# A change to a kernel

A Trainium2 kernel in Tile for eight cores. Each change is traced through the code before it is run; then its result is given, and at the end why.

## The inputs

From the reference program:

~~~python
D_MODEL = 2048
BATCH = 1
SEQ = 512
DEPTH = 1
A_HEADS = 16
A_KV_HEADS = 4
A_HEAD_DIM = 64
A_GROUP = A_HEADS // A_KV_HEADS
WINDOW = 128
A_BLOCK = 128
A_Q_WIDTH = A_HEADS * A_HEAD_DIM
A_KV_WIDTH = A_KV_HEADS * A_HEAD_DIM
N_BUCKETS = 32
MAX_DISTANCE = 128
B_HEADS = 4
B_KEY_DIM = 128
B_VAL_DIM = 256
B_QK_WIDTH = B_HEADS * B_KEY_DIM
B_V_WIDTH = B_HEADS * B_VAL_DIM
B_GATE_RANK = 16
B_GATE_TAU = 16.0
B_CHUNK = 64
D_FF = -(-(8 * D_MODEL) // (3 * 256)) * 256
EPS = 1e-6
NEG_INF = -1e30
IN_SPLITS = (A_Q_WIDTH, A_KV_WIDTH, A_KV_WIDTH,
             B_QK_WIDTH, B_QK_WIDTH, B_V_WIDTH, B_GATE_RANK, B_V_WIDTH,
             D_MODEL, D_MODEL)
IN_WIDTH = sum(IN_SPLITS)
kernel_name = "hybrid_swa_sink_gla_gated_merge"
_drawn_inputs = setup_float32
def setup_float32(seed: int = 0) -> dict:
    key = jax.random.key(0)
    ks = jax.random.split(key, 20)
    L = DEPTH
    def w(k, shape, fan_in):
        return jax.random.normal(k, shape, jnp.float32) * (fan_in ** -0.5)
    def gain(k, shape):
        return 1.0 + 0.02 * jax.random.normal(k, shape, jnp.float32)
    return {
        "x": jax.random.normal(ks[0], (BATCH, SEQ, D_MODEL), jnp.float32),
        "norm_mix_g": gain(ks[1], (L, D_MODEL)),
        "w_in": w(ks[2], (L, D_MODEL, IN_WIDTH), D_MODEL),
        "sinks": 0.5 * jax.random.normal(ks[3], (L, A_HEADS), jnp.float32),
        "rel_bias": 0.5 * jax.random.normal(ks[4], (N_BUCKETS, A_HEADS), jnp.float32),
        "w_gate_up": w(ks[5], (L, B_GATE_RANK, B_QK_WIDTH), B_GATE_RANK),
        "b_gate": 0.1 * jax.random.normal(ks[6], (L, B_QK_WIDTH), jnp.float32),
        "gla_norm_g": gain(ks[7], (L, B_VAL_DIM)),
        "w_proj_a": w(ks[8], (L, A_Q_WIDTH, D_MODEL), A_Q_WIDTH),
        "w_proj_b": w(ks[9], (L, B_V_WIDTH, D_MODEL), B_V_WIDTH),
        "w_out": w(ks[10], (L, D_MODEL, D_MODEL), D_MODEL),
        "norm_ffn_g": gain(ks[11], (L, D_MODEL)),
        "w_ffn_gate": w(ks[12], (L, D_MODEL, D_FF), D_MODEL),
        "w_ffn_up": w(ks[13], (L, D_MODEL, D_FF), D_MODEL),
        "w_ffn_down": w(ks[14], (L, D_FF, D_MODEL), D_FF),
        "norm_final_g": gain(ks[15], (D_MODEL,)),
    }
def setup_float32(seed=0):
    import zlib
    import numpy as np
    out = dict(_drawn_inputs(seed))
    spreads = {}
    factors = {'norm_mix_g': 3.677,
     'sinks': 64.0,
     'b_gate': 3.666,
     'gla_norm_g': 8.0,
     'norm_ffn_g': 12.559,
     'norm_final_g': 7.537}
    for name, (base, spread) in spreads.items():
        noise = np.random.default_rng([zlib.crc32(name.encode()), seed]).standard_normal(out[name].shape)
        drawn = base * np.exp(spread * noise) if base else spread * noise
        out[name] = __import__('jax').numpy.asarray(drawn.astype(out[name].dtype))
    for name, factor in factors.items():
        out[name] = (out[name] * factor).astype(out[name].dtype)
    return out
def setup_inputs():
    return {k: jnp.asarray(v).astype(jnp.bfloat16) for k, v in setup_float32(0).items()}
~~~

## The kernel

This version passes the check below.

~~~python
import math
import ml_dtypes
import numpy as np
import concourse.bass as bass
from concourse import mybir
BF = mybir.dt.bfloat16
F32 = mybir.dt.float32
I32 = mybir.dt.int32
ACT = mybir.ActivationFunctionType
ALU = mybir.AluOpType
AX = mybir.AxisListType
GROUPS = [list(range(8))]
EPS = 1e-6
NEG = -1e30
C_QA, C_KV, C_QK, C_VB, C_GL, C_OG, C_GA, C_GB = 0, 1024, 1536, 2560, 3584, 3600, 4624, 6672
def input_shard_spec():
    cores = ("core_a", "core_b", "hbm")
    return {
        "w_proj_a": (None, None, cores),
        "w_proj_b": (None, None, cores),
        "w_out": (None, None, cores),
        "w_ffn_gate": (None, None, cores),
        "w_ffn_up": (None, None, cores),
        "w_ffn_down": (None, None, cores),
        "norm_ffn_g": (None, cores),
        "norm_final_g": (cores,),
        "rel_bias": (None, cores),
        "sinks": (None, cores),
    }
def _bias_table():
    t = np.zeros((33, 384), np.float32)
    t[32, :] = NEG
    for i in range(128, 256):
        d = 255 - i
        if d < 16:
            b = d
        else:
            v = np.log(np.float32(d) / np.float32(16)) / np.float32(math.log(8.0)) * np.float32(16)
            b = min(16 + int(v), 31)
        t[32, i] = 0.0
        t[b, i] = 1.0
    return t.astype(ml_dtypes.bfloat16)
def _const_bf16():
    t = np.zeros((128, 193), np.float32)
    t[:, 0:128] = np.eye(128)
    p = np.arange(128)[:, None] % 64
    t[:, 128:192] = (p <= np.arange(64)[None, :])
    t[:, 192] = 1.0
    return t.astype(ml_dtypes.bfloat16)
def _const_f32():
    t = np.zeros((128, 192), np.float32)
    t[:, 0:128] = np.eye(128)
    t[:, 128:192] = (np.arange(128)[:, None] % 64 == np.arange(64)[None, :])
    return t
def _pair_select():
    t = np.zeros((8, 8, 128), np.float32)
    for c in range(8):
        t[c, (c // 2) * 2, :] = 1.0
        t[c, (c // 2) * 2 + 1, :] = 1.0
    return t
class Arena:
    TOP = 192 * 1024
    def __init__(self, pool):
        self.pool, self.placed = pool, []
    def tile(self, shape, dtype, name, first, last):
        n = int(np.prod(shape[1:])) * (4 if dtype == F32 else 2)
        n = (n + 31) // 32 * 32
        clash = sorted((o, o + s) for o, s, f, l in self.placed if not (l < first or last < f))
        if first >= 3:
            at = self.TOP - n
            for lo, hi in sorted(clash, key=lambda c: -c[1]):
                if at >= hi:
                    break
                at = min(at, lo - n)
        else:
            at = 0
            for lo, hi in clash:
                if at + n <= lo:
                    break
                at = max(at, hi)
        assert 0 <= at and at + n <= self.TOP, (name, at, n)
        return self._put(at, n, shape, dtype, name, first, last)
    def high(self, shape, dtype, name, first, last):
        n = int(np.prod(shape[1:])) * (4 if dtype == F32 else 2)
        return self._put(self.TOP - n, n, shape, dtype, name, first, last)
    def _put(self, at, n, shape, dtype, name, first, last):
        assert all(f > last or l < first or o >= at + n or o + m <= at for o, m, f, l in self.placed), name
        self.placed.append((at, n, first, last))
        return self.pool.tile(list(shape), dtype, name=name, tag=name, offset=at)
class Weave:
    def __init__(self):
        self.sides = []
    def add(self, gen, wait):
        self.sides.append([gen, wait])
    def tick(self, cost):
        for s in list(self.sides):
            s[1] -= cost
            while s[1] <= 0:
                try:
                    s[1] += next(s[0])
                except StopIteration:
                    self.sides.remove(s)
                    break
    def drain(self):
        while self.sides:
            self.tick(1.0)
def kernel(tc, ins, outs):
    nc = tc.nc
    E = mybir.EngineType
    with (
        tc.sbuf_pool(name="arena", bufs=1) as arena_pool,
        tc.sbuf_pool(name="tmp", bufs=2) as tmp,
        tc.psum_pool(name="psum", bufs=1) as psum,
        tc.tile_pool(name="scratch", bufs=1, space=bass.MemoryType.DRAM) as dram,
        tc.manual_schedule(engines={E.PE, E.Activation, E.DVE, E.Pool, E.SP}),
    ):
        _body(tc, nc, ins, outs, Arena(arena_pool), tmp, psum, dram)
def _body(tc, nc, ins, outs, arena, tmp, psum, dram):
    V, S, G, T = nc.vector, nc.scalar, nc.gpsimd, nc.tensor
    SYNC = mybir.DependencyInfo(mybir.DependencyClass.Sync, mybir.DependencyReason.DATA)
    def at(shape, dtype, name, first=0, last=9):
        return arena.tile(shape, dtype, name, first, last)
    def mm_ps(shape=(128, 512)):
        return psum.tile(list(shape), F32, name="mm", tag="mm", bufs=3)
    def aux(shape=(128, 512), dtype=F32):
        return psum.tile(list(shape), dtype, name="aux", tag="aux", bufs=5)
    def load(dst, src, after=None, eng=None):
        i = (eng or nc.sync).dma_start(out=dst, in_=src)
        if after is not None:
            tc.add_manual_dep(i.ins, after.ins.name, SYNC, reason="weight prefetch window")
        return i
    x = ins["x"][0]
    w_in = ins["w_in"][0]
    def w_cols(lo, n, k0=0, k1=16):
        return w_in[k0 * 128 : k1 * 128, bass.ds(lo, n)].rearrange("(k p) f -> p k f", p=128)
    cb = at([128, 193], BF, "cb")
    cf = at([128, 192], F32, "cf")
    cols = at([128, 16], F32, "cols")
    cols2 = at([128, 4], F32, "cols2")
    gfin = at([128, 256], BF, "gfin")
    epsc = at([128, 1], F32, "epsc")
    onec = at([128, 1], F32, "onec")
    mhalf = at([128, 2], F32, "mhalf")
    hres = at([128, 4, 256], F32, "hres")
    xres = at([128, 4, 256], BF, "xres", 0, 4)
    sga = at([128, 2, 512], BF, "sga", 0, 3)
    sgb = at([128, 2, 512], BF, "sgb", 0, 3)
    wo = at([128, 16, 256], BF, "wo", 0, 4)
    wpa = at([128, 8, 256], BF, "wpa", 0, 3)
    wpb = at([128, 8, 256], BF, "wpb", 0, 3)
    r_ya = at([128, 8, 512], BF, "r_ya", 0, 3)
    r_ob = at([128, 8, 512], BF, "r_ob", 0, 3)
    wgu = arena.high([128, 16, 1408], BF, "wgu", 0, 6)
    ident = cb[:, 0:128]
    ident_f = cf[:, 0:128]
    rows = at([16, 128], BF, "rows", 0, 0)
    rows2 = at([4, 128], BF, "rows2", 0, 0)
    xs = at([128, 1024], BF, "xs", 0, 0)
    sq_junk = at([128, 1024], BF, "sq_junk", 0, 0)
    relb = at([33, 2], BF, "relb", 0, 0)
    onehot = at([33, 384], BF, "onehot", 0, 0)
    warm = at([128, 512], BF, "warm", 0, 0)
    w1 = at([128, 16, 128], BF, "w1", 0, 0)
    w2 = at([128, 16, 80], BF, "w2", 0, 0)
    xch = [at([128, 4, 512], BF, f"xc{c}", 0, 0) for c in range(4)]
    sink_bc = at([128, 2], BF, "sink_bc", 0, 2)
    nsink = at([128, 2], F32, "nsink", 0, 2)
    wgup = at([80, 128], BF, "wgup", 0, 2)
    psel = at([8, 128], F32, "psel", 0, 2)
    xT = at([128, 16, 512], BF, "xT", 0, 2)
    r_rs = at([128, 8, 64], F32, "r_rs", 0, 2)
    r_qk = at([128, 8, 512], BF, "r_qk", 0, 2)
    r_kv = at([64, 8, 512], BF, "r_kv", 0, 2)
    r_sq = at([8, 512], F32, "r_sq", 0, 2)
    w3 = at([128, 16, 128], BF, "w3", 0, 1.5)
    w4 = at([128, 16, 128], BF, "w4", 0, 1.5)
    bias_m = at([128, 2, 256], BF, "bias_m", 0, 2)
    t2 = at([80, 512], BF, "t2", 0, 2)
    rst = at([128, 8, 64], F32, "rst", 0, 2)
    qz = at([128, 2, 512], BF, "qz", 0, 2)
    vpad = at([128, 4, 192], BF, "vpad", 0, 2)
    kz = at([128, 4, 2, 128], BF, "kz", 0, 2)
    ab = at([128, 4, 128], BF, "ab", 0, 2)
    rbc = r_rs[:].rearrange("p r t -> p (r t)")
    inl = nc.inline_tensor
    tbl_bf, tbl_f, tbl_oh, tbl_ps = (
        inl(_const_bf16(), "tbl_bf"),
        inl(_const_f32(), "tbl_f32"),
        inl(_bias_table(), "tbl_onehot"),
        inl(_pair_select(), "tbl_pair"),
    )
    V.memset(warm[:], 0.0)
    V.memset(epsc[:], EPS)
    V.memset(onec[:], 1.0)
    V.memset(mhalf[:], -0.5)
    V.memset(relb[:], 1.0)
    V.memset(rst[:], 1.0)
    V.memset(rst[:, :, 0:1], 0.0)
    V.memset(qz[64:128, 0, :], 0.0)
    V.memset(qz[0:64, 1, :], 0.0)
    V.memset(vpad[:], 0.0)
    V.memset(kz[:], 0.0)
    V.memset(ab[:], 0.0)
    load(cb[:], tbl_bf[:, :], eng=S)
    load(rows[:], ins["norm_mix_g"][0].rearrange("(k p) -> k p", p=128), eng=S)
    S.preload_act_table_set("natural_log_exp_and_others")
    def x_load(c):
        load(xch[c][:], x[:, c * 512 : (c + 1) * 512].rearrange("(t p) d -> p t d", p=128))
    x_load(0)
    load(relb[0:32, :], ins["rel_bias"][:, :], eng=G)
    load(onehot[:], tbl_oh[:, :], eng=G)
    pid = nc.partition_id()
    head = pid // 2
    load(w1[:], w_cols(C_QK + pid * 128, 128))
    x_load(1)
    x_load(2)
    load(w2[:, :, 0:64], w_cols(C_KV + pid * 64, 64))
    load(w2[:, :, 64:80], w_cols(C_GL, 16))
    x_load(3)
    load(w3[:], w_cols(C_QA + pid * 128, 128))
    load(w4[:], w_cols(C_VB + pid * 128, 128))
    load(xs[0:64, :], x[bass.ds(pid * 64, 64), 0:1024], eng=G)
    load(xs[64:128, :], x[bass.ds(pid * 64, 64), 1024:2048], eng=G)
    load(cf[:], tbl_f[:, :], eng=G)
    load(rows2[0:2, :], ins["norm_ffn_g"][0].rearrange("(k p) -> k p", p=128), eng=G)
    load(rows2[2:3, :], ins["gla_norm_g"][0:1, bass.ds((pid % 2) * 128, 128)], eng=G)
    load(rows2[3:4, :], ins["b_gate"][0:1, bass.ds(head * 128, 128)], eng=G)
    load(wgup[64:80, :], ins["w_gate_up"][0, :, bass.ds(head * 128, 128)], eng=G)
    load(sink_bc[:], ins["sinks"][0:1, :].to_broadcast([128, 2]), eng=G)
    load(psel[:], tbl_ps[bass.ds(pid, 1), :, :].rearrange("a r m -> (a r) m"), eng=G)
    wv = Weave()
    MM512, MM256 = 0.263, 0.131
    with tc.collective(
        replica_groups=GROUPS, shared_outs=[r_rs[:], r_qk[:], r_kv[:], r_sq[:], r_ya[:], r_ob[:]], sems=6
    ) as cc:
        s_rs, s_qk, s_kv, s_sq, s_ya, s_ob = cc.sems
        def gather(sem, dst, src, pat, **kw):
            inc = cc.remote_dma_broadcast_einops(dst, src, remote_sem=sem, repeat=pat, **kw)
            cc.wait_inc(sem, inc, acquire=[dst])
        pw = aux()
        for i in range(9):
            T.matmul(pw[:], lhsT=warm[:, 0:128], rhs=warm[:], start=True, stop=True)
        pc = aux([128, 16], BF)
        T.transpose(pc[:], rows[:], cb[0:16, 0:16])
        V.tensor_copy(cols[:], pc[:])
        ps1, ps2 = mm_ps(), mm_ps()
        pts = {}
        bias_d = dram.tile([2, 128, 384], BF, name="bias_d")
        bias_b = at([128, 2, 384], BF, "bias_b", 0, 0)
        ssx = at([128, 1], F32, "ssx", 0, 0)
        lnx = at([128, 64], F32, "lnx", 0, 0)
        rsl = at([128, 64], F32, "rsl", 0, 0)
        def x_transpose(k):
            c, j = divmod(k, 4)
            pts[k] = aux([128, 512], BF)
            for t in range(4):
                T.transpose(pts[k][:, t * 128 : (t + 1) * 128], xch[c][:, t, j * 128 : (j + 1) * 128], ident)
            if k % 2 == 0:
                V.tensor_scalar(xT[:, k, :], pts[k][:], cols[:, k : k + 1], None, ALU.mult)
            else:
                S.activation(xT[:, k, :], pts[k][:], ACT.Copy, scale=cols[:, k : k + 1])
        def x_rms_a():
            S.activation(sq_junk[:], xs[:], ACT.Square, accum_out=ssx[:])
        def x_rms_b():
            prs = aux([128, 64])
            T.matmul(prs[:], lhsT=ssx[:].to_broadcast([128, 128]), rhs=cf[:, 128:192], start=True, stop=True)
            S.activation(lnx[:], prs[:], ACT.Ln, bias=epsc[:], scale=1.0 / 2048)
            S.activation(rsl[:], lnx[:], ACT.Exp, scale=-0.5)
            gather(s_rs, r_rs[:], rsl[:], "R p c -> S p R c")
        def small_cols():
            pc2 = aux([128, 4], BF)
            T.transpose(pc2[:], rows2[:], cb[0:4, 0:4])
            V.tensor_copy(cols2[:], pc2[:])
            V.tensor_scalar(nsink[:], sink_bc[:], -1.0, None, ALU.mult)
        def bias_table():
            for j in range(2):
                pb = aux([128, 384])
                T.matmul(pb[:], lhsT=relb[:, j : j + 1].to_broadcast([33, 128]), rhs=onehot[:], start=True, stop=True)
                V.tensor_copy(bias_b[:, j, :], pb[:])
            load(bias_d[:].rearrange("h p i -> p h i"), bias_b[:])
            bd = bias_d[:]
            skew = bass.AP(bd.tensor, bd.offset + 127, [[383, 128], [128 * 384, 2], [1, 256]])
            load(bias_m[:], skew)
        def stay_warm(n):
            for _ in range(n):
                T.matmul(pw[:], lhsT=warm[:, 0:128], rhs=warm[:], start=True, stop=True)
        def first_mm(ps, w, c):
            for k in range(4 * c, 4 * c + 4):
                T.matmul(ps, lhsT=w[:, k, :], rhs=xT[:, k, :], start=k == 0, stop=k == 15)
        def x_chunk(c):
            for k in range(4 * c, 4 * c + 4):
                x_transpose(k)
        x_chunk(0)
        stay_warm(7)
        bias_table()
        first_mm(ps1[:], w1, 0)
        stay_warm(2)
        x_chunk(1)
        first_mm(ps1[:], w1, 1)
        x_chunk(2)
        x_rms_a()
        first_mm(ps1[:], w1, 2)
        for c in range(3):
            first_mm(ps2[0:80, :], w2, c)
        x_rms_b()
        x_chunk(3)
        small_cols()
        first_mm(ps2[0:80, :], w2, 3)
        first_mm(ps1[:], w1, 3)
        t1 = at([128, 512], BF, "t1", 1, 2)
        V.tensor_mul(t2[:], ps2[0:80, :], rbc[0:80, :])
        gather(s_kv, r_kv[:], t2[0:64, :], "R p c -> S p R c")
        V.tensor_mul(t1[:], ps1[:], rbc)
        gather(s_qk, r_qk[:], t1[:], "R p c -> S p R c")
        w5 = at([128, 16, 128], BF, "w5", 1, 2)
        wga = at([128, 16, 256], BF, "wga", 1, 2)
        wgb = at([128, 16, 256], BF, "wgb", 1.7, 2)
        ks = at([128, 512], BF, "ks", 1, 2)
        vs = at([64, 512], BF, "vs", 1, 2)
        ya = at([128, 512], BF, "ya", 1, 2)
        def attention():
            st = {}
            def scores(b):
                k0, w = (0, 128) if b == 0 else ((b - 1) * 128, 256)
                ps = aux([128, 2, w])
                T.matmul(ps[:], lhsT=ident, rhs=bias_m[:, :, 256 - w : 256], start=True, stop=False)
                for j in range(2):
                    T.matmul(
                        ps[:, j, :],
                        lhsT=qz[:, j, b * 128 : b * 128 + 128],
                        rhs=ks[:, k0 : k0 + w],
                        start=False,
                        stop=j == 1,
                    )
                nm = tmp.tile([128, 2], F32, name="nm")
                es = tmp.tile([128, 2], F32, name="es")
                den = tmp.tile([128, 2], F32, name="den")
                p = tmp.tile([128, 2, 256], BF, name="p")
                V.tensor_reduce(nm[:], ps[:], AX.X, ALU.max, negate=True)
                V.tensor_tensor(nm[:], nm[:], nsink[:], ALU.min)
                V.tensor_tensor(es[:], nm[:], nsink[:], ALU.subtract)
                for j in range(2):
                    S.activation(
                        p[:, j, 0:w], ps[:, j, :], ACT.Exp, bias=nm[:, j : j + 1], accum_out=den[:, j : j + 1]
                    )
                S.activation(es[:], es[:], ACT.Exp)
                st[b] = (p, es, den)
            def finish(b):
                p, es, den = st[b]
                nk = 1 if b == 0 else 2
                w = nk * 128
                V.tensor_add(den[:], den[:], es[:])
                V.reciprocal(den[:], den[:])
                for j in range(2):
                    V.tensor_scalar(p[:, j, 0:w], p[:, j, 0:w], den[:, j : j + 1], None, ALU.mult)
            def context(b):
                p, es, den = st[b]
                nk = 1 if b == 0 else 2
                pt = aux([128, 2 * nk, 128], BF)
                for j in range(2):
                    for n in range(nk):
                        T.transpose(pt[:, j * nk + n, :], p[:, j, n * 128 : (n + 1) * 128], ident)
                pT = tmp.tile([128, 4, 128], BF, name="pT")
                S.activation(pT[:, 0 : 2 * nk, :], pt[:], ACT.Copy)
                return pT
            def values(b, pT):
                nk = 1 if b == 0 else 2
                k0 = 0 if b == 0 else b - 1
                po = aux([128, 128])
                for j in range(2):
                    for n in range(nk):
                        T.matmul(
                            po[:],
                            lhsT=vpad[:, k0 + n, 64 * (1 - j) : 64 * (1 - j) + 128],
                            rhs=pT[:, j * nk + n, :],
                            start=j == 0 and n == 0,
                            stop=j == 1 and n == nk - 1,
                        )
                S.activation(ya[:, b * 128 : b * 128 + 128], po[:], ACT.Copy)
            yield 2.2
            scores(0)
            yield 1.3
            scores(1)
            yield 1.3
            finish(0)
            yield 1.2
            for b in range(4):
                pT = context(b)
                if b < 2:
                    scores(b + 2)
                yield 1.2
                values(b, pT)
                if b < 3:
                    finish(b + 1)
                    yield 1.5
            yield 0.8
            gather(s_ya, r_ya[:], ya[:], "R p c -> S p R c")
        f5 = lambda n: at([128, 512], F32, n, 1, 2)
        h5 = lambda n: at([128, 512], BF, n, 1, 2)
        ga_, gr_, gc_, eb = f5("ga_"), f5("gr_"), f5("gc_"), f5("eb")
        enl = at([128, 2, 512], F32, "enl", 1, 2)
        enb, ebl = enl[:, 0, :], enl[:, 1, :]
        og, opre = f5("og"), enl[:, 0, :]
        rg, sg = gr_, ga_
        qd, kd, kst, vT, osq, ob = h5("qd"), h5("kd"), h5("kst"), h5("vT"), h5("osq"), h5("ob")
        nbg = at([128, 1], F32, "nbg", 1, 2)
        dec = at([128, 8], F32, "dec", 1, 2)
        vt = at([128, 4, 128], BF, "vt", 1, 2)
        stf = enl[:].rearrange("p a (b v) -> p (a b) v", v=128)
        stb = at([128, 8, 128], BF, "stb", 1, 2)
        sqs = eb[0:1, :]
        def gla_decay():
            bg = cols2[:, 3:4]
            V.tensor_scalar(nbg[:], bg, -1.0, None, ALU.mult)
            pz = aux()
            T.matmul(pz[:], lhsT=wgup[64:80, :], rhs=t2[64:80, :], start=True, stop=True)
            S.activation(ga_[:], pz[:], ACT.Abs, bias=bg)
            S.activation(gr_[:], pz[:], ACT.Relu, bias=nbg[:], scale=-1.0)
            S.activation(ga_[:], ga_[:], ACT.Exp, scale=-1.0)
            S.activation(ga_[:], ga_[:], ACT.Ln, bias=onec[:])
            yield 1.5
            kvh = r_kv[:, bass.ds(head, 1), :].rearrange("p a t -> p (a t)")
            V.tensor_copy(ks[0:64, :], kvh)
            V.tensor_copy(ks[64:128, :], kvh)
            V.tensor_copy(vs[:], r_kv[:, bass.ds(head + 4, 1), :].rearrange("p a t -> p (a t)"))
            yield 1.6
            V.tensor_add(gr_[:], gr_[:], ga_[:])
            V.tensor_tensor_scan(gc_[:], rst[:].rearrange("p a b -> p (a b)"), gr_[:], 0.0, ALU.mult, ALU.add)
            gcc = gc_[:].rearrange("p (n c) -> p n c", c=64)
            glast = gcc[:, :, 63:64]
            V.tensor_tensor(
                ebl.rearrange("p (n c) -> p n c", c=64), gcc, glast.to_broadcast([128, 8, 64]), ALU.subtract
            )
            S.activation(eb[:], gc_[:], ACT.Exp, scale=-1.0 / 16)
            S.activation(enb, gc_[:], ACT.Exp, scale=1.0 / 16)
            S.activation(ebl, ebl, ACT.Exp, scale=1.0 / 16)
            S.activation(dec[:], glast.rearrange("p n a -> p (n a)"), ACT.Exp, scale=-1.0 / 16)
            yield 0.6
            pv = aux([128, 4, 64], BF)
            for b in range(4):
                T.transpose(pv[:, b, :], vs[:, b * 128 : (b + 1) * 128], cb[0:64, 0:64])
            S.activation(vpad[:, :, 64:128], pv[:], ACT.Copy)
            yield 2.4
            qv = r_qk[:, bass.ds(head, 1), :].rearrange("p a t -> p (a t)")
            kv = r_qk[:, bass.ds(head + 4, 1), :].rearrange("p a t -> p (a t)")
            G.tensor_mul(kst[:], kv, ebl)
            V.scalar_tensor_tensor(qd[:], qv, 128.0**-0.5, eb[:], ALU.mult, ALU.mult)
            V.tensor_mul(kd[:], kv, enb)
        def gla_core():
            pkt = aux([128, 4, 128], BF)
            for b in range(4):
                T.transpose(pkt[:, b, :], kst[:, b * 128 : (b + 1) * 128], ident)
            S.activation(kz[0:64, :, 0, :], pkt[0:64], ACT.Copy)
            S.activation(kz[64:128, :, 1, :], pkt[64:128], ACT.Copy)
            pvt = aux([128, 4, 128], BF)
            for b in range(4):
                T.transpose(pvt[:, b, :], vT[:, b * 128 : (b + 1) * 128], ident)
            V.tensor_copy(vt[:], pvt[:])
            pa = aux([128, 4, 128])
            for b in range(4):
                sl = slice(b * 128, (b + 1) * 128)
                T.matmul(pa[:, b, :], lhsT=kd[:, sl], rhs=qd[:, sl], start=b == 0, stop=b == 3)
            for u in range(2):
                sl = slice(64 * u, 64 * u + 64)
                V.tensor_mul(ab[sl, :, sl], pa[sl, :, sl], cb[sl, 128:192].unsqueeze(1).to_broadcast([64, 4, 64]))
            yield 1.6
            for hb in range(2):
                nn = 4 if hb == 0 else 3
                pd = aux([128, 4, 128])
                for i in range(nn):
                    n = hb * 4 + i
                    T.matmul(
                        pd[:, i, :], lhsT=kz[:, n // 2, n % 2, :], rhs=vt[:, n // 2, :], start=i == 0, stop=i == nn - 1
                    )
                for i in range(nn):
                    n = hb * 4 + i
                    if n == 0:
                        V.tensor_copy(stf[:, 1, :], pd[:, 0, :])
                    else:
                        V.scalar_tensor_tensor(
                            stf[:, n + 1, :], stf[:, n, :], dec[:, n : n + 1], pd[:, i, :], ALU.mult, ALU.add
                        )
                    S.activation(stb[:, n + 1, :], stf[:, n + 1, :], ACT.Copy)
                yield 1.0
            yield 2.6
            po = aux()
            for b in range(4):
                T.matmul(po[:, b * 128 : (b + 1) * 128], lhsT=vt[:, b, :], rhs=ab[:, b, :], start=b == 0, stop=False)
            for n in range(1, 8):
                sl = slice(n * 64, n * 64 + 64)
                T.matmul(po[:, sl], lhsT=stb[:, n, :], rhs=qd[:, sl], start=False, stop=n == 7)
            S.activation(osq[:], po[:], ACT.Square)
            S.activation(opre, po[:], ACT.Copy)
            yield 1.2
            pq = aux([1, 512])
            T.matmul(pq[:], lhsT=cb[:, 192:193], rhs=osq[:], start=True, stop=True)
            S.activation(sqs, pq[:], ACT.Copy)
            gather(s_sq, r_sq[:], sqs, "R p c -> S (R p) c")
            yield 4.0
            prb = aux()
            T.matmul(prb[:], lhsT=psel[:], rhs=r_sq[:], start=True, stop=True)
            S.activation(rg[:], prb[:], ACT.Ln, bias=epsc[:], scale=1.0 / 256)
            S.activation(rg[:], rg[:], ACT.Exp, scale=-0.5)
            V.tensor_mul(og[:], opre, og[:])
            V.tensor_mul(ob[:], og[:], rg[:])
            gather(s_ob, r_ob[:], ob[:], "R p c -> S p R c")
        def proj(w, cs=slice(0, 128), on_first=None):
            ps = mm_ps()
            for k in range(16):
                m = T.matmul(ps[:], lhsT=w[:, k, cs], rhs=xT[:, k, :], start=k == 0, stop=k == 15)
                if k == 0 and on_first:
                    on_first(m)
                wv.tick(MM512)
            return ps
        wv.add(gla_decay(), 0.0)
        ps3 = proj(w3, on_first=lambda m: load(w5[:], w_cols(C_OG + pid * 128, 128), after=m))
        for j in range(2):
            sl = slice(64 * j, 64 * j + 64)
            V.scalar_tensor_tensor(qz[sl, j, :], ps3[sl, :], 0.125, rbc[sl, :], ALU.mult, ALU.mult)
        wv.add(attention(), 0.3)
        def pre4(m):
            load(wga[:], w_cols(C_GA + pid * 256, 256), after=m)
        ps4 = proj(w4, on_first=pre4)
        V.tensor_mul(vT[:], ps4[:], rbc)
        wv.add(gla_core(), 0.9)
        kp = lambda a: a.rearrange("(k p) f -> p k f", p=128)
        wg_s, wu_s = ins["w_ffn_gate"][0], ins["w_ffn_up"][0]
        def load_gu(dst, src, lo, n, k0, after):
            load(wgu[:, k0 : k0 + 8, dst : dst + n], kp(src[k0 * 128 : k0 * 128 + 1024, lo : lo + n]), after=after)
        def pre5(m):
            load(wgb[:], w_cols(C_GB + pid * 256, 256), after=m)
            load(wpa[:], kp(ins["w_proj_a"][0]), after=m)
            load(wpb[:], kp(ins["w_proj_b"][0]), after=m)
        ps5 = proj(w5, on_first=pre5)
        V.tensor_mul(og[:], ps5[:], rbc)
        S.activation(sg[:], og[:], ACT.Exp, scale=-1.0)
        S.activation(sg[:], sg[:], ACT.Ln, bias=onec[:])
        S.activation(sg[:], sg[:], ACT.Exp, scale=-1.0)
        V.scalar_tensor_tensor(og[:], og[:], cols2[:, 2:3], sg[:], ALU.mult, ALU.mult)
        def pre0(m):
            load(wo[:], kp(ins["w_out"][0]), after=m)
        def pre1(m):
            load_gu(0, wg_s, 0, 704, 0, m)
        def pre2(m):
            load_gu(0, wg_s, 0, 704, 8, m)
        def pre3(m):
            load(xres[:], x[:, bass.ds(pid * 256, 256)].rearrange("(t p) d -> p t d", p=128), after=m)
            load(gfin[:], ins["norm_final_g"][:].unsqueeze(0).to_broadcast([128, 256]), after=m)
            load_gu(768, wu_s, 0, 640, 0, m)
        pres = [pre0, pre1, pre2, pre3]
        for g, (wt, sgt) in enumerate(((wga, sga), (wgb, sgb))):
            for m in range(2):
                psg = proj(wt, slice(m * 128, m * 128 + 128), on_first=pres[g * 2 + m])
                V.tensor_mul(sgt[:, m, :], psg[:], rbc)
        wv.drain()
        for sgt in (sga, sgb):
            S.activation(sgt[:], sgt[:], ACT.Sigmoid)
    r_m = [at([128, 8, 2, 256], BF, f"r_m{i}", 3, 4) for i in range(2)]
    r_h = [at([128, 8, 2, 258], BF, f"r_h{i}", 3, 6) for i in range(2)]
    wd = at([128, 44, 256], BF, "wd", 4, 9)
    with tc.collective(replica_groups=GROUPS, shared_outs=[r[:] for r in r_m + r_h], sems=8) as cc:
        def gather(sem, dst, src, pat, **kw):
            inc = cc.remote_dma_broadcast_einops(dst, src, remote_sem=cc.sems[sem], repeat=pat, **kw)
            cc.wait_inc(cc.sems[sem], inc, acquire=[dst])
        mg = at([128, 2, 2, 256], BF, "mg", 3, 4)
        for hf in range(2):
            tsl = slice(hf * 256, hf * 256 + 256)
            for m in range(2):
                msl = slice(m * 128, m * 128 + 128)
                psa = mm_ps([128, 256])
                for k in range(8):
                    first = T.matmul(psa[:], lhsT=wpa[:, k, msl], rhs=r_ya[:, k, tsl], start=k == 0, stop=k == 7)
                if hf == 0 and m == 0:
                    load_gu(768, wu_s, 0, 640, 8, first)
                psb = mm_ps([128, 256])
                for k in range(8):
                    T.matmul(psb[:], lhsT=wpb[:, k, msl], rhs=r_ob[:, k, tsl], start=k == 0, stop=k == 7)
                ta = tmp.tile([128, 256], F32, name="ta")
                tb = tmp.tile([128, 256], F32, name="tb")
                V.tensor_mul(ta[:], psa[:], sga[:, m, tsl])
                V.tensor_mul(tb[:], psb[:], sgb[:, m, tsl])
                V.tensor_add(mg[:, hf, m, :], ta[:], tb[:])
                gather(hf * 2 + m, r_m[hf][:, :, m, :], mg[:, hf, m, :], "R p t -> S p R t")
        hT = at([128, 4, 258], BF, "hT", 3, 5)
        hbs = {}
        def out_mm(tt, ps, lo, hi):
            hf, t = divmod(tt, 2)
            for n in range(lo, hi):
                m, r = divmod(n, 8)
                mi = T.matmul(
                    ps[:],
                    lhsT=r_m[hf][:, r, m, t * 128 : t * 128 + 128],
                    rhs=wo[:, r * 2 + m, :],
                    start=n == 0,
                    stop=n == 15,
                )
            if hi == 16:
                hb_ = tmp.tile([128, 256], BF, name="hb_")
                V.tensor_add(hb_[:], ps[:], xres[:, tt, :])
                V.tensor_add(hres[:, tt, :], ps[:], xres[:, tt, :])
                hj = tmp.tile([128, 256], BF, name="hj")
                S.activation(hj[:], hres[:, tt, :], ACT.Square, accum_out=hT[:, tt, 256:258].bitcast(F32))
                hbs[tt] = hb_
            return mi
        def h_send(u):
            ph = aux([128, 2, 128], BF)
            for m in range(2):
                T.transpose(ph[:, m, :], hbs[u][:, m * 128 : m * 128 + 128], ident)
            S.activation(hT[:, u, 0:128], ph[:, 0, :], ACT.Copy, scale=cols2[:, 0:1])
            V.tensor_scalar(hT[:, u, 128:256], ph[:, 1, :], cols2[:, 1:2], None, ALU.mult)
            gather(
                4 + u,
                r_h[u // 2][:, :, u % 2, :].bitcast(I32),
                hT[:, u, :].bitcast(I32),
                "R p c -> S p R c",
            )
        pso = [mm_ps([128, 256])]
        mi = out_mm(0, pso[0], 0, 16)
        load(wgu[:, :, 704:768], kp(wu_s[:, 640:704]), after=mi)
        for tt in range(1, 4):
            pso.append(mm_ps([128, 256]))
            out_mm(tt, pso[tt], 0, 8)
            h_send(tt - 1)
            out_mm(tt, pso[tt], 8, 16)
        rz = [at([128, 256], F32, f"rz{hf}", 5, 6) for hf in range(2)]
        def z_rms_a(hf):
            ssh = tmp.tile([128, 2], F32, name="ssh")
            sv = r_h[hf][:, :, :, 256:258].bitcast(F32)
            V.tensor_reduce(ssh[:], sv.rearrange("p r t a -> p (t a) r"), AX.X, ALU.add)
            V.tensor_scalar(ssh[:], ssh[:], 1.0 / 2048, EPS, ALU.mult, ALU.add)
            rsh = tmp.tile([128, 2], F32, name="rsh")
            G.tensor_tensor(rsh[:], ssh[:], mhalf[:], ALU.pow)
            return rsh
        def z_rms_b(hf, rsh):
            prz = aux([128, 256])
            for t in range(2):
                T.matmul(
                    prz[:, t * 128 : t * 128 + 128],
                    lhsT=rsh[:, t : t + 1].to_broadcast([128, 128]),
                    rhs=ident_f,
                    start=t == 0,
                    stop=t == 1,
                )
            V.tensor_copy(rz[hf][:], prz[:])
        def ffn_mm(hf, m, mid=None):
            ps = mm_ps([128, 256])
            for k in range(16):
                j = k % 2
                i = T.matmul(
                    ps[:],
                    lhsT=wgu[:, k, m * 128 : m * 128 + 128],
                    rhs=r_h[hf][:, k // 2, :, j * 128 : j * 128 + 128],
                    start=k == 0,
                    stop=k == 15,
                )
                if k == 0:
                    first = i
                if k == 9 and mid:
                    mid()
            return ps, first
        def mid0():
            h_send(3)
            z_rms_b(0, z_rms_a(0))
        pg0 = ffn_mm(0, 0, mid0)
    S.preload_act_table_set("silu_and_others")
    r_a = [at([128, 8, 5, 256], BF, f"r_a{i}", 5, 9) for i in range(2)]
    r_t = [at([128, 4, 256], BF, f"r_t{i}", 5, 9) for i in range(2)]
    r_f = [at([128, 8, 258], BF, f"r_f{i}", 7, 9) for i in range(4)]
    yos = [at([128, 8, 256], BF, f"yo{i}", 8, 9) for i in range(2)]
    wdn = ins["w_ffn_down"][0]
    with tc.collective(replica_groups=GROUPS, shared_outs=[r[:] for r in r_a + r_t], sems=8) as cc:
        def gather(sem, dst, src, pat, **kw):
            inc = cc.remote_dma_broadcast_einops(dst, src, remote_sem=cc.sems[sem], repeat=pat, **kw)
            cc.wait_inc(cc.sems[sem], inc, acquire=[dst])
        a_s = [at([128, 5, 256], BF, f"a_s{hf}", 5, 7) for hf in range(2)]
        a_t = [at([64, 256], BF, f"a_t{hf}", 5, 7) for hf in range(2)]
        wdr = wdn.rearrange("(r q) f -> q r f", q=704)
        wdv = wd[:, 0:40, :].rearrange("p (r j) f -> p r j f", j=5)
        for hf in range(2):
            for i in range(5):
                pg, first = pg0 if (hf, i) == (0, 0) else ffn_mm(hf, i)
                g1 = tmp.tile([128, 256], BF, name="g1")
                u1 = tmp.tile([128, 256], BF, name="u1")
                V.tensor_mul(g1[:], pg[:], rz[hf][:])
                S.activation(g1[:], g1[:], ACT.Silu)
                pu, _ = ffn_mm(hf, 6 + i)
                V.tensor_mul(u1[:], pu[:], rz[hf][:])
                V.tensor_mul(a_s[hf][:, i, :], g1[:], u1[:])
                if i in (1, 3, 4):
                    lo = {1: 0, 3: 2, 4: 4}[i]
                    gather(
                        hf * 4 + {1: 0, 3: 1, 4: 2}[i],
                        r_a[hf][:, :, lo : i + 1, :],
                        a_s[hf][:, lo : i + 1, :],
                        "R p a t -> S p R a t",
                    )
                if hf == 0:
                    load(wdv[:, :, i, :], wdr[i * 128 : i * 128 + 128], after=first)
                    if i == 3:
                        rsh = z_rms_a(1)
                    elif i == 4:
                        z_rms_b(1, rsh)
            pl, first = ffn_mm(hf, 5)
            g1 = tmp.tile([128, 256], BF, name="g1")
            u1 = tmp.tile([128, 256], BF, name="u1")
            V.tensor_mul(g1[0:64, :], pl[0:64, :], rz[hf][0:64, :])
            S.activation(g1[0:64, :], g1[0:64, :], ACT.Silu)
            V.tensor_mul(u1[0:64, :], pl[64:128, :], rz[hf][64:128, :])
            V.tensor_mul(a_t[hf][:], g1[0:64, :], u1[0:64, :])
            gather(hf * 4 + 3, r_t[hf][:], a_t[hf][:], "R (a p) t -> S (R p) a t", sizes={"a": 4})
            if hf == 0:
                for r in range(8):
                    load(
                        wd[16 * r : 16 * r + 16, 40:44, :],
                        wdn[r * 704 + 640 : r * 704 + 704, :].rearrange("(a p) f -> p a f", a=4),
                        after=first,
                    )
    S.preload_act_table_set("natural_log_exp_and_others")
    with tc.collective(replica_groups=GROUPS, shared_outs=[r[:] for r in r_f], sems=4) as cc:
        def send(tt, pay):
            inc = cc.remote_dma_broadcast_einops(
                r_f[tt][:].bitcast(I32), pay[:].bitcast(I32), remote_sem=cc.sems[tt], repeat="R p c -> S p R c"
            )
            cc.wait_inc(cc.sems[tt], inc, acquire=[r_f[tt][:]])
        def final(tt):
            sf = tmp.tile([128, 1], F32, name="sf")
            V.tensor_reduce(sf[:], r_f[tt][:, :, 256:258].bitcast(F32).rearrange("p r a -> p (r a)"), AX.X, ALU.add)
            S.activation(sf[:], sf[:], ACT.Ln, bias=epsc[:], scale=1.0 / 2048)
            S.activation(sf[:], sf[:], ACT.Exp, scale=-0.5)
            yo = yos[tt % 2]
            o = outs[0][0, tt * 128 : tt * 128 + 128, :].rearrange("t (r d) -> t r d", r=8)
            for q in (0, 4):
                V.tensor_scalar(yo[:, q : q + 2, :], r_f[tt][:, q : q + 2, 0:256], sf[:], None, ALU.mult)
                S.activation(yo[:, q + 2 : q + 4, :], r_f[tt][:, q + 2 : q + 4, 0:256], ACT.Copy, scale=sf[:])
                nc.sync.dma_start(out=o[:, q : q + 4, :], in_=yo[:, q : q + 4, :])
        for tt in range(4):
            hf, t = divmod(tt, 2)
            tsl = slice(t * 128, t * 128 + 128)
            ps = mm_ps([128, 256])
            order = [(r, j) for j in range(5) for r in range(8)]
            for n, (r, j) in enumerate(order):
                T.matmul(ps[:], lhsT=r_a[hf][:, r, j, tsl], rhs=wd[:, r * 5 + j, :], start=n == 0, stop=False)
            for a in range(4):
                T.matmul(ps[:], lhsT=r_t[hf][:, a, tsl], rhs=wd[:, 40 + a, :], start=False, stop=a == 3)
            if tt > 0:
                final(tt - 1)
            h2 = tmp.tile([128, 256], F32, name="h2")
            pay = tmp.tile([128, 258], BF, name="pay")
            hj = tmp.tile([128, 256], BF, name="hj")
            V.tensor_add(h2[:], ps[:], hres[:, tt, :])
            S.activation(hj[:], h2[:], ACT.Square, accum_out=pay[:, 256:258].bitcast(F32))
            V.tensor_mul(pay[:, 0:256], h2[:], gfin[:])
            send(tt, pay)
        final(3)
~~~

## The check

Each version is built for the chip and then run in the instruction-level simulator with its race detector on. The run must end, and the outputs must be finite and agree with the reference within bounds. A version can fail by a data race, a semaphore race, a deadlock, NaN or inf, wrong values, a read of memory that it has not written, or a refusal by the build. The simulator fills memory that was never written with NaN and refuses most reads of bytes that still belong to an earlier tile. Tile gives a tile its slot at its first write; tiles of one tag take their slots in the order in which the code first writes them, while other ready work may be reordered; a deadlock over slots is found when the kernel is built.

## Change 1, to the kernel above

~~~diff
--- before.py
+++ after.py
@@ -209,6 +209,9 @@
     x_load(0)
     load(relb[0:32, :], ins["rel_bias"][:, :], eng=G)
     load(onehot[:], tbl_oh[:, :], eng=G)
+    load(rows2[0:2, :], ins["norm_ffn_g"][0].rearrange("(k p) -> k p", p=128), eng=G)
+    load(cf[:], tbl_f[:, :], eng=G)
+    load(sink_bc[:], ins["sinks"][0:1, :].to_broadcast([128, 2]), eng=G)
     pid = nc.partition_id()
     head = pid // 2
     load(w1[:], w_cols(C_QK + pid * 128, 128))
@@ -217,16 +220,11 @@
     load(w2[:, :, 0:64], w_cols(C_KV + pid * 64, 64))
     load(w2[:, :, 64:80], w_cols(C_GL, 16))
     x_load(3)
-    load(w3[:], w_cols(C_QA + pid * 128, 128))
-    load(w4[:], w_cols(C_VB + pid * 128, 128))
     load(xs[0:64, :], x[bass.ds(pid * 64, 64), 0:1024], eng=G)
     load(xs[64:128, :], x[bass.ds(pid * 64, 64), 1024:2048], eng=G)
-    load(cf[:], tbl_f[:, :], eng=G)
-    load(rows2[0:2, :], ins["norm_ffn_g"][0].rearrange("(k p) -> k p", p=128), eng=G)
     load(rows2[2:3, :], ins["gla_norm_g"][0:1, bass.ds((pid % 2) * 128, 128)], eng=G)
     load(rows2[3:4, :], ins["b_gate"][0:1, bass.ds(head * 128, 128)], eng=G)
     load(wgup[64:80, :], ins["w_gate_up"][0, :, bass.ds(head * 128, 128)], eng=G)
-    load(sink_bc[:], ins["sinks"][0:1, :].to_broadcast([128, 2]), eng=G)
     load(psel[:], tbl_ps[bass.ds(pid, 1), :, :].rearrange("a r m -> (a r) m"), eng=G)
     wv = Weave()
     MM512, MM256 = 0.263, 0.131
@@ -280,32 +278,36 @@
             load(bias_d[:].rearrange("h p i -> p h i"), bias_b[:])
             bd = bias_d[:]
             skew = bass.AP(bd.tensor, bd.offset + 127, [[383, 128], [128 * 384, 2], [1, 256]])
-            load(bias_m[:], skew)
+            return skew
         def stay_warm(n):
             for _ in range(n):
                 T.matmul(pw[:], lhsT=warm[:, 0:128], rhs=warm[:], start=True, stop=True)
         def first_mm(ps, w, c):
             for k in range(4 * c, 4 * c + 4):
-                T.matmul(ps, lhsT=w[:, k, :], rhs=xT[:, k, :], start=k == 0, stop=k == 15)
+                m = T.matmul(ps, lhsT=w[:, k, :], rhs=xT[:, k, :], start=k == 0, stop=k == 15)
+            return m
         def x_chunk(c):
             for k in range(4 * c, 4 * c + 4):
                 x_transpose(k)
         x_chunk(0)
         stay_warm(7)
-        bias_table()
-        first_mm(ps1[:], w1, 0)
+        skew = bias_table()
+        m = first_mm(ps1[:], w1, 0)
         stay_warm(2)
         x_chunk(1)
         first_mm(ps1[:], w1, 1)
         x_chunk(2)
+        load(w3[:], w_cols(C_QA + pid * 128, 128), after=m)
+        load(bias_m[:], skew)
         x_rms_a()
-        first_mm(ps1[:], w1, 2)
+        m = first_mm(ps1[:], w1, 2)
+        load(w4[:], w_cols(C_VB + pid * 128, 128), after=m)
         for c in range(3):
             first_mm(ps2[0:80, :], w2, c)
         x_rms_b()
         x_chunk(3)
+        first_mm(ps2[0:80, :], w2, 3)
         small_cols()
-        first_mm(ps2[0:80, :], w2, 3)
         first_mm(ps1[:], w1, 3)
         t1 = at([128, 512], BF, "t1", 1, 2)
         V.tensor_mul(t2[:], ps2[0:80, :], rbc[0:80, :])
@@ -388,11 +390,11 @@
                 pT = context(b)
                 if b < 2:
                     scores(b + 2)
-                yield 1.2
+                yield 1.7
                 values(b, pT)
                 if b < 3:
                     finish(b + 1)
-                    yield 1.5
+                    yield 1.7
             yield 0.8
             gather(s_ya, r_ya[:], ya[:], "R p c -> S p R c")
         f5 = lambda n: at([128, 512], F32, n, 1, 2)
@@ -504,12 +506,14 @@
             V.tensor_mul(og[:], opre, og[:])
             V.tensor_mul(ob[:], og[:], rg[:])
             gather(s_ob, r_ob[:], ob[:], "R p c -> S p R c")
-        def proj(w, cs=slice(0, 128), on_first=None):
+        def proj(w, cs=slice(0, 128), on_first=None, on_mid=None):
             ps = mm_ps()
             for k in range(16):
                 m = T.matmul(ps[:], lhsT=w[:, k, cs], rhs=xT[:, k, :], start=k == 0, stop=k == 15)
                 if k == 0 and on_first:
                     on_first(m)
+                if k == 7 and on_mid:
+                    on_mid(m)
                 wv.tick(MM512)
             return ps
         wv.add(gla_decay(), 0.0)
@@ -531,26 +535,31 @@
             load(wgb[:], w_cols(C_GB + pid * 256, 256), after=m)
             load(wpa[:], kp(ins["w_proj_a"][0]), after=m)
             load(wpb[:], kp(ins["w_proj_b"][0]), after=m)
+            load(wo[:], kp(ins["w_out"][0]), after=m)
         ps5 = proj(w5, on_first=pre5)
         V.tensor_mul(og[:], ps5[:], rbc)
-        S.activation(sg[:], og[:], ACT.Exp, scale=-1.0)
-        S.activation(sg[:], sg[:], ACT.Ln, bias=onec[:])
-        S.activation(sg[:], sg[:], ACT.Exp, scale=-1.0)
-        V.scalar_tensor_tensor(og[:], og[:], cols2[:, 2:3], sg[:], ALU.mult, ALU.mult)
+        def og_gate():
+            yield 1.0
+            S.activation(sg[:], og[:], ACT.Exp, scale=-1.0)
+            yield 1.0
+            S.activation(sg[:], sg[:], ACT.Ln, bias=onec[:])
+            yield 1.0
+            S.activation(sg[:], sg[:], ACT.Exp, scale=-1.0)
+            V.scalar_tensor_tensor(og[:], og[:], cols2[:, 2:3], sg[:], ALU.mult, ALU.mult)
+        wv.add(og_gate(), 0.3)
         def pre0(m):
-            load(wo[:], kp(ins["w_out"][0]), after=m)
+            load_gu(0, wg_s, 0, 704, 0, m)
+            load(xres[:], x[:, bass.ds(pid * 256, 256)].rearrange("(t p) d -> p t d", p=128), after=m)
+            load(gfin[:], ins["norm_final_g"][:].unsqueeze(0).to_broadcast([128, 256]), after=m)
         def pre1(m):
-            load_gu(0, wg_s, 0, 704, 0, m)
-        def pre2(m):
             load_gu(0, wg_s, 0, 704, 8, m)
         def pre3(m):
-            load(xres[:], x[:, bass.ds(pid * 256, 256)].rearrange("(t p) d -> p t d", p=128), after=m)
-            load(gfin[:], ins["norm_final_g"][:].unsqueeze(0).to_broadcast([128, 256]), after=m)
             load_gu(768, wu_s, 0, 640, 0, m)
-        pres = [pre0, pre1, pre2, pre3]
+        pres = [pre0, None, None, pre3]
+        mids = [None, pre1, None, None]
         for g, (wt, sgt) in enumerate(((wga, sga), (wgb, sgb))):
             for m in range(2):
-                psg = proj(wt, slice(m * 128, m * 128 + 128), on_first=pres[g * 2 + m])
+                psg = proj(wt, slice(m * 128, m * 128 + 128), on_first=pres[g * 2 + m], on_mid=mids[g * 2 + m])
                 V.tensor_mul(sgt[:, m, :], psg[:], rbc)
         wv.drain()
         for sgt in (sga, sgb):
@@ -570,7 +579,7 @@
                 psa = mm_ps([128, 256])
                 for k in range(8):
                     first = T.matmul(psa[:], lhsT=wpa[:, k, msl], rhs=r_ya[:, k, tsl], start=k == 0, stop=k == 7)
-                if hf == 0 and m == 0:
+                if hf == 1 and m == 0:
                     load_gu(768, wu_s, 0, 640, 8, first)
                 psb = mm_ps([128, 256])
                 for k in range(8):
@@ -658,14 +667,16 @@
                 if k == 9 and mid:
                     mid()
             return ps, first
+        rs0 = []
         def mid0():
             h_send(3)
-            z_rms_b(0, z_rms_a(0))
+            rs0.append(z_rms_a(0))
         pg0 = ffn_mm(0, 0, mid0)
     S.preload_act_table_set("silu_and_others")
     r_a = [at([128, 8, 5, 256], BF, f"r_a{i}", 5, 9) for i in range(2)]
     r_t = [at([128, 4, 256], BF, f"r_t{i}", 5, 9) for i in range(2)]
-    r_f = [at([128, 8, 258], BF, f"r_f{i}", 7, 9) for i in range(4)]
+    r_f = [at([128, 8, 258], BF, f"r_f{i}", 7, 9) for i in range(3)]
+    r_l = [at([128, 8, 130], BF, f"r_l{i}", 7, 9) for i in range(2)]
     yos = [at([128, 8, 256], BF, f"yo{i}", 8, 9) for i in range(2)]
     wdn = ins["w_ffn_down"][0]
     with tc.collective(replica_groups=GROUPS, shared_outs=[r[:] for r in r_a + r_t], sems=8) as cc:
@@ -676,14 +687,21 @@
         a_t = [at([64, 256], BF, f"a_t{hf}", 5, 7) for hf in range(2)]
         wdr = wdn.rearrange("(r q) f -> q r f", q=704)
         wdv = wd[:, 0:40, :].rearrange("p (r j) f -> p r j f", j=5)
+        def first_z():
+            z_rms_b(0, rs0[0])
         for hf in range(2):
+            def gate_mul(g1, pg):
+                V.tensor_mul(g1[:], pg[:], rz[hf][:])
+                S.activation(g1[:], g1[:], ACT.Silu)
             for i in range(5):
                 pg, first = pg0 if (hf, i) == (0, 0) else ffn_mm(hf, i)
                 g1 = tmp.tile([128, 256], BF, name="g1")
                 u1 = tmp.tile([128, 256], BF, name="u1")
-                V.tensor_mul(g1[:], pg[:], rz[hf][:])
-                S.activation(g1[:], g1[:], ACT.Silu)
-                pu, _ = ffn_mm(hf, 6 + i)
+                if (hf, i) != (0, 0):
+                    gate_mul(g1, pg)
+                pu, _ = ffn_mm(hf, 6 + i, first_z if (hf, i) == (0, 0) else None)
+                if (hf, i) == (0, 0):
+                    gate_mul(g1, pg)
                 V.tensor_mul(u1[:], pu[:], rz[hf][:])
                 V.tensor_mul(a_s[hf][:, i, :], g1[:], u1[:])
                 if i in (1, 3, 4):
@@ -716,39 +734,62 @@
                         after=first,
                     )
     S.preload_act_table_set("natural_log_exp_and_others")
-    with tc.collective(replica_groups=GROUPS, shared_outs=[r[:] for r in r_f], sems=4) as cc:
-        def send(tt, pay):
+    with tc.collective(replica_groups=GROUPS, shared_outs=[r[:] for r in r_f + r_l], sems=5) as cc:
+        def send(i, dst, pay):
             inc = cc.remote_dma_broadcast_einops(
-                r_f[tt][:].bitcast(I32), pay[:].bitcast(I32), remote_sem=cc.sems[tt], repeat="R p c -> S p R c"
+                dst.bitcast(I32), pay[:].bitcast(I32), remote_sem=cc.sems[i], repeat="R p c -> S p R c"
             )
-            cc.wait_inc(cc.sems[tt], inc, acquire=[r_f[tt][:]])
+            cc.wait_inc(cc.sems[i], inc, acquire=[dst])
         def final(tt):
             sf = tmp.tile([128, 1], F32, name="sf")
-            V.tensor_reduce(sf[:], r_f[tt][:, :, 256:258].bitcast(F32).rearrange("p r a -> p (r a)"), AX.X, ALU.add)
+            if tt < 3:
+                sq = r_f[tt][:, :, 256:258].bitcast(F32).rearrange("p r a -> p (r a)")
+                V.tensor_reduce(sf[:], sq, AX.X, ALU.add)
+                parts = [(r_f[tt], slice(0, 256))]
+            else:
+                s2 = tmp.tile([128, 1], F32, name="s2")
+                for r, d in zip(r_l, (s2, sf)):
+                    V.tensor_reduce(d[:], r[:, :, 128:130].bitcast(F32).rearrange("p r a -> p (r a)"), AX.X, ALU.add)
+                V.tensor_add(sf[:], sf[:], s2[:])
+                parts = [(r_l[c], slice(c * 128, c * 128 + 128)) for c in range(2)]
             S.activation(sf[:], sf[:], ACT.Ln, bias=epsc[:], scale=1.0 / 2048)
             S.activation(sf[:], sf[:], ACT.Exp, scale=-0.5)
             yo = yos[tt % 2]
             o = outs[0][0, tt * 128 : tt * 128 + 128, :].rearrange("t (r d) -> t r d", r=8)
             for q in (0, 4):
-                V.tensor_scalar(yo[:, q : q + 2, :], r_f[tt][:, q : q + 2, 0:256], sf[:], None, ALU.mult)
-                S.activation(yo[:, q + 2 : q + 4, :], r_f[tt][:, q + 2 : q + 4, 0:256], ACT.Copy, scale=sf[:])
+                for r, cs in parts:
+                    w = cs.stop - cs.start
+                    V.tensor_scalar(yo[:, q : q + 2, cs], r[:, q : q + 2, 0:w], sf[:], None, ALU.mult)
+                    S.activation(yo[:, q + 2 : q + 4, cs], r[:, q + 2 : q + 4, 0:w], ACT.Copy, scale=sf[:])
                 nc.sync.dma_start(out=o[:, q : q + 4, :], in_=yo[:, q : q + 4, :])
-        for tt in range(4):
+        def down(ps, hf, tsl, cs):
+            for n, (r, j) in enumerate((r, j) for j in range(5) for r in range(8)):
+                T.matmul(ps, lhsT=r_a[hf][:, r, j, tsl], rhs=wd[:, r * 5 + j, cs], start=n == 0, stop=False)
+            for a in range(4):
+                T.matmul(ps, lhsT=r_t[hf][:, a, tsl], rhs=wd[:, 40 + a, cs], start=False, stop=a == 3)
+        def payload(ps, tt, cs, pay):
+            w = cs.stop - cs.start
+            h2 = tmp.tile([128, 256], F32, name="h2")
+            hj = tmp.tile([128, 256], BF, name="hj")
+            V.tensor_add(h2[:, 0:w], ps, hres[:, tt, cs])
+            S.activation(hj[:, 0:w], h2[:, 0:w], ACT.Square, accum_out=pay[:, w : w + 2].bitcast(F32))
+            V.tensor_mul(pay[:, 0:w], h2[:, 0:w], gfin[:, cs])
+        for tt in range(3):
             hf, t = divmod(tt, 2)
-            tsl = slice(t * 128, t * 128 + 128)
             ps = mm_ps([128, 256])
-            order = [(r, j) for j in range(5) for r in range(8)]
-            for n, (r, j) in enumerate(order):
-                T.matmul(ps[:], lhsT=r_a[hf][:, r, j, tsl], rhs=wd[:, r * 5 + j, :], start=n == 0, stop=False)
-            for a in range(4):
-                T.matmul(ps[:], lhsT=r_t[hf][:, a, tsl], rhs=wd[:, 40 + a, :], start=False, stop=a == 3)
+            down(ps[:], hf, slice(t * 128, t * 128 + 128), slice(0, 256))
             if tt > 0:
                 final(tt - 1)
-            h2 = tmp.tile([128, 256], F32, name="h2")
             pay = tmp.tile([128, 258], BF, name="pay")
-            hj = tmp.tile([128, 256], BF, name="hj")
-            V.tensor_add(h2[:], ps[:], hres[:, tt, :])
-            S.activation(hj[:], h2[:], ACT.Square, accum_out=pay[:, 256:258].bitcast(F32))
-            V.tensor_mul(pay[:, 0:256], h2[:], gfin[:])
-            send(tt, pay)
+            payload(ps[:], tt, slice(0, 256), pay)
+            send(tt, r_f[tt][:], pay)
+        for c in range(2):
+            ps = mm_ps([128, 128])
+            cs = slice(c * 128, c * 128 + 128)
+            down(ps[:], 1, slice(128, 256), cs)
+            if c == 0:
+                final(2)
+            pay = tmp.tile([128, 130], BF, name=f"pay{c}")
+            payload(ps[:], 3, cs, pay)
+            send(3 + c, r_l[c][:], pay)
         final(3)
~~~

### Trace

1. Hunks in order.
 - Prologue: the `rows2[0:2]`, `cf` and `sink_bc` loads move up on the Pool queue. The `w3` and `w4` loads leave the prologue.
 - `bias_table` returns `skew`. On SP, `w3` waits for matmul k=3 of ps1, then the `bias_m` load follows, then `w4` waits for k=11. `small_cols` moves behind `first_mm(ps2, w2, 3)`.
 - Attention: yields become 1.7 and 1.7.
 - `proj` gains `on_mid`. `wo`, `xres`, `gfin` and the first gate halves move. `og_gate` becomes a Weave side.
 - The up-weight half `load_gu(768, wu_s, 0, 640, 8, first)` moves to hf=1.
 - `z_rms_b(0, ...)` moves into the next collective, inside `ffn_mm(0, 6)`.
 - `r_f` drops to 3 tiles, and two `r_l` tiles [128, 8, 130] appear. Semaphores go from 4 to 5. Tile tt=3 is split in two column halves. New tmp tags are `s2`, `pay0` and `pay1`.

2. SP queue at the start. The order is x0, w1, x1, x2, w2 (two loads), x3, bias_d store, w3, bias_m, w4. Could w3's wait block something its own matmul needs? That matmul needs w1 and xT[0..3], from x0; both are issued earlier. w4's matmul k=11 needs xch[2], also earlier. bias_m reads bias_d after the store, and `scores` reads bias_m much later. Each wait points backwards, so no cycle arises here.

3. Bytes under the moved loads. `w3` and `w4` live 0 to 1.5 in the arena, so no stage-0 tile shares their bytes. `wgb` (first 1.7) may share them, but its load comes in `pre5`, after all ps3 and ps4 matmuls in the code. `wo`, `xres`, `gfin` and `wgu` all have first=0, so nothing earlier owns their bytes. `cf` is read first in `x_rms_b`, and `rows2` and `sink_bc` in `small_cols`, all after their loads.

4. `og_gate` against `gla_core`. Does `V.tensor_mul(og[:], opre, og[:])` come before the gate is finished? `gla_core` is added before ps5 with 0.9 and then yields 1.6, 1.0, 1.0, 2.6, 1.2 and 4.0: its last part runs at about 12.3. One `proj` costs 16 × 0.263 = 4.21. `og_gate` is added at 4.21 with 0.3 and three yields of 1.0: its last part runs at about 7.5. The product therefore meets the gated og. `sg = ga_`: the last reader of ga_ is `V.tensor_add(gr_[:], gr_[:], ga_[:])` at about 3.1 of ps3, long past. `rg = gr_` is written only at 12.3.

5. Attention timing. From the end of ps3: 0.3 + 2.2 + 1.3 + 1.3 + 1.2 = 6.3, then 3 × 3.4 + 1.7 + 0.8, giving 19.0, below 6 × 4.21 = 25.2. The s_ya gather now follows the s_ob gather; both have their own semaphore, and every core uses the same order. Does an aux tile straddle a yield and exhaust the five slots? In scores, context, values and every part of `gla_core`, each aux tile's readers are written before the next yield. The slots turn over in code order.

6. The up weights. wgu[:, 8:16, 768:1408] is loaded at hf=1, m=0, with `first` from that trip. Columns 704 to 767 are still loaded after `out_mm(0, ...)`. All columns are covered.

7. The moved `z_rms_b`. `rs0.append(z_rms_a(0))` runs at k=9 of pg0; `first_z` at k=9 of `ffn_mm(0, 6)` writes `rz[0]`; `gate_mul` and the u1 product follow in the code. At that point pg0 and pu hold two of three mm slots, and prz takes an aux slot. The second `rsh` comes at i=3 and the tag has two slots. rz (5 to 6) shares no bytes with r_h, r_a or a_s, whose lifetimes overlap it. Nothing reads rz early.

8. The last collective. `send` uses indices 0, 1, 2, then 3 + c = 3, 4, within `sems=5`. `accum_out=pay[:, w : w + 2]` with w=128 starts at byte 256, a legal fp32 address. 130 bf16 elements bitcast to 65 I32 on both sides. `final(3)` adds both partial sums and writes yo columns 0..127 and 128..255 for each q. `final(2)` at c=0 waits on sem 2, sent before by every core. The values agree with the old form.

9. Arena space. r_f was 4 × 4128 = 16512; now 3 × 4128 + 2 × 2080 = 16544, 32 bytes more, in a late stage that totals well below the top. The tight stage is 1 to 2: roughly 90 KB of long-lived tiles, 48 KB of stage 0–2 tiles and 56 KB of stage-1 tiles, nearly 196608, and unchanged.

10. tmp space. The arena spans to `TOP = 192 * 1024`, since `wgu` sits at the top. The Trainium skill's SBUF page gives about 208 KiB usable per partition on trn2, after the 16 KiB descriptor scratch. That leaves 212992 − 196608 = 16384 bytes for tmp with `bufs=2`. Does tmp still fit?
 - Before: p, pT, ta, tb, h2 at 1024 each = 5120. hb_, hj, g1, u1 at 512 = 2048. pay 516, padded to 544. nm, es, den, ssh, rsh, sf at 32 each = 192. Sum 7904, twice 15808: it fits with 576 to spare.
 - After: `name=f"pay{c}"` makes two new tags of 260 bytes, padded to 288 each, and `s2` takes 32. That is 608, twice 1216, and the total is 17024, 640 bytes over.
 - Without padding: 7728 + 524 = 8252, twice 16504, still 120 over.

11. Could something give the bytes back? The tmp pool stays open over the whole body, and without `offset=`, as in tmp, slots are shared only under one tag. `pay0` and `pay1` share neither with each other nor with `pay`, which stays for tt = 0..2. No tmp tag is removed. What remains open is whether the builder's limit is exactly 208 KiB. The fullness of the arena, with aliases such as `sg = ga_` and `wgb` starting at 1.7, fits a top that cannot be raised.

12. Weighing. No ordering, slot, semaphore or value fault was found in steps 2 to 8. The one finding is the tmp pool overrun of 640 bytes, which would be met at build before any run and on every schedule. Should the limit be looser than stated, the riskiest new access is the late rz write, closed by step 7. The forecast is a refusal by the build for lack of SBUF space.

Verdict before the run: the build refuses it (chance of passing: 36 in 100).

### Result

The version was refused by the build.

~~~text
ValueError: Not enough space for pool "tmp" with 16.625 kb per partition, max_allocated=0 in MemoryType.SB. There was 15.84375 kb per partition left
Pool allocated at kernel.py:144
~~~

## Trying a fix

Step 10 found this overrun: its 17024 bytes are the message's 16.625 kb for pool "tmp". Only 15.84375 kb, 16224 bytes, was left, so the excess is 800. `name=f"pay{c}"` set it off; those payloads can share the `pay` tag, whose slots are large enough.

~~~diff
--- before.py
+++ after.py
@@ -790,5 +790,5 @@
             if c == 0:
                 final(2)
-            pay = tmp.tile([128, 130], BF, name=f"pay{c}")
+            pay = tmp.tile([128, 130], BF, name="pay")
             payload(ps[:], 3, cs, pay)
             send(3 + c, r_l[c][:], pay)
~~~

Dropping two tags of 288 bytes in two slots frees 1152, so tmp needs 15872 of 16224 bytes. The 130-column payloads reuse slots first held by tt = 1 and 2, whose sends are issued earlier and wait on neither half, so no cycle arises. Each send still covers exactly its tile's 130 written columns. The remaining risk is a run fault in the moved loads, og_gate or r_l that the build refusal hid; steps 2 to 8 found none. Chance of passing: 85 in 100.

The patched version passed the check.

The run confirms that the patched build fits and passes the check; it was not run on a chip. The patch cures the fault and keeps both column halves. It gives up their own slots: each half now waits until an earlier `pay` tile's send has read its source. The tag has two slots, so they were first held by tt = 0 and 1, and tt = 2 already reuses one of them; the argument stands, since all three sends are issued before the halves. The forecast's fear of a fault hidden behind the refusal did not come true. The moved loads, `og_gate` and `r_l` passed only together; no run tested one alone.

## Why change 1 failed

The deciding rule, that a pool must fit the space left when it is built, comes from the message. Tag sharing comes from the Tile rules: in a pool like `tmp`, whose tiles have no `offset=`, every tag keeps `bufs` slots as large as its largest tile, for as long as the pool is open, and only tiles under one tag share them. Before the change, the fourth row tile's payload used the `pay` tag like the others, which kept `tmp` inside the room.

On a chip. The build refuses this version, so no program exists and nothing reaches a chip.

The trace in hindsight. The forecast of a refusal was right, and step 10 decided it: its demand was exact to the byte.

False figures, all from the assumed room:
- Step 10, "16384 bytes for tmp": 16224.
- "576 to spare": 416.
- "640 bytes over", repeated in step 12: 800.
- "still 120 over" without padding: 16504 − 16224 = 280.

Step 9, "56 KB of stage-1 tiles": the listed tiles sum to 48192 bytes; about 56 KB results only by adding `w3` and `w4`, whose span ends at 1.5, before `wgb` begins at 1.7.

Step 11's "fits a top that cannot be raised" was a guess. The result gives the room left for `tmp`, slightly below the assumed figure; whether the limit itself is exactly 208 KiB it does not say. The reason for the missing 160 bytes is not printed. The patched version keeps the lines that steps 2 to 7 cleared; of those in step 8 it changes only the tag of the two halves' `pay` tile.

To carry over. When a change adds a tag to an SBUF pool whose tiles have no `offset=`, or enlarges one, and little space is left beside the other pools, add up every tag of the pool, rounded to 32 bytes and times `bufs`, against the space left. Treat 208 KiB minus the arena as an upper bound: here 160 bytes fewer were available.
